# A change to a kernel

A Trainium2 kernel in raw Bass. Each change is traced through the code before it is run; then its result is given, and at the end why.

## The inputs

From the reference program:

~~~python
D_MODEL = 1024
BATCH = 1
SEQ = 256
DEPTH = 2
N_EVEN = (DEPTH + 1) // 2
N_ODD = DEPTH // 2
NORM_EPS = 1e-6
D_FF = 2816
CONV_WIDTH = D_MODEL // 2
CONV_GROUPS = 8
CONV_TAPS = 3
RWKV_WIDTH = D_MODEL - CONV_WIDTH
RWKV_HEAD = 64
RWKV_HEADS = RWKV_WIDTH // RWKV_HEAD
DECAY_RANK = 32
ICLR_RANK = 32
GATE_RANK = 96
RWKV_GN_EPS = 64e-5
RWKV_SHIFT_COLS = 3 * RWKV_WIDTH + DECAY_RANK + ICLR_RANK + GATE_RANK
EVEN_IN = 3 * CONV_WIDTH + RWKV_SHIFT_COLS
_RWKV_SPLITS = (RWKV_WIDTH, 2 * RWKV_WIDTH, 3 * RWKV_WIDTH,
                3 * RWKV_WIDTH + DECAY_RANK, 3 * RWKV_WIDTH + DECAY_RANK + ICLR_RANK)
MLA_HEADS = 8
Q_RANK = 384
KV_RANK = 256
NOPE_DIM = 128
ROPE_DIM = 64
V_DIM = 128
QK_DIM = NOPE_DIM + ROPE_DIM
ODD_IN = Q_RANK + KV_RANK + ROPE_DIM
ROPE_THETA = 10000.0
Q_BLOCK = 128
ATTN_SCALE = QK_DIM ** -0.5
DEPTH_2 = 1
CHUNK = 64
D_CONV = 512
CONV_WIDTH_2 = 31
N_HEADS = 8
HEAD_DIM = 64
D_ATTN = N_HEADS * HEAD_DIM
D_MIX = D_CONV + D_ATTN
EPS = 1e-6
def setup_inputs(seed=0):
    out = dict(first_inputs(seed))
    for name, value in second_inputs(seed + 1).items():
        if name != "x":
            out[name + "_2"] = value
    return out
def setup_inputs(seed=0):
    import zlib
    import numpy as np
    out = dict(_drawn_inputs(seed))
    spreads = {}
    factors = {'rwkv_w_up': 3.009,
     'rwkv_k_k': 4.663,
     'rwkv_k_a': 7.826,
     'rwkv_ln_w': 8.0,
     'rwkv_ln_b': 5.745,
     'mla_q_a_norm': 8.0,
     'mla_kv_a_norm': 8.0,
     'mla_q_norm': 8.0,
     'mla_k_norm': 8.0,
     'ffn1_norm_2': 3.399,
     'conv_b_2': 3.432,
     'conv_ln_b_2': 7.648,
     'out_norm_conv_2': 12.328,
     'ffn2_norm_2': 4.72,
     'mix_norm_2': 3.93,
     'conv_ln_g_2': 4.027,
     'out_norm_attn_2': 8.0}
    for name, (base, spread) in spreads.items():
        noise = np.random.default_rng([zlib.crc32(name.encode()), seed]).standard_normal(out[name].shape)
        drawn = base * np.exp(spread * noise) if base else spread * noise
        out[name] = __import__('jax').numpy.asarray(drawn.astype(out[name].dtype))
    for name, factor in factors.items():
        out[name] = (out[name] * factor).astype(out[name].dtype)
    return out
~~~

## The kernel

This version passes the check below. Parts that the changes do not touch are left out, as marked.

~~~python
from contextlib import ExitStack
import numpy as np
import concourse.bass as bass
from concourse import mybir
F32 = mybir.dt.float32
F32R = mybir.dt.float32r
I32 = mybir.dt.int32
ALU = mybir.AluOpType
ACT = mybir.ActivationFunctionType
X = mybir.AxisListType.X
P = 128
T = 256
D = 1024
KD = D // P
F_FF = 2816
NORM_EPS = 1e-6
GU, DN = 2048, 1024
# ... lines 18 to 38 left out
class Steps:
    def __init__(self, sem, names):
        self.sem, self.value, self.finished = sem, {n: i + 1 for i, n in enumerate(names)}, 0
        assert len(self.value) == len(names)
    def done(self, instruction, name):
        self.finished += 1
        assert self.value[name] == self.finished, (name, self.value[name], self.finished)
        instruction.then_inc(self.sem, 1)
# ... lines 47 to 49 left out
for _name, _n in (("ident", P), ("ones", P), ("head_ones", P), ("inv_freq", ROPE // 2),
# ... lines 51 to 53 left out
    CONST_COLS[_name] = slice(_at, _at + _n)
# ... lines 55 to 86 left out
for _name, _n in (("norms", NORMS * KD), ("conv_w", CONV_TAPS * 4), ("mu", 14), ("a0", 4),
# ... lines 88 to 90 left out
    PARAM_COLS[_name] = slice(_at, _at + _n)
# ... lines 92 to 185 left out
    o = list(rows(a["w_out_2"][0]))
    o = o[4:] + o[:4]
    add(ag[0][0:4], ag[0][4:6])
    add(ag[0][6:8] + k[0:2], k[2:4])
    add(k[4:8], f)
    add(q[0:4], q[4:6])
    add(q[6:8] + ag[1][0:2], ag[1][2:4])
    add(ag[1][4:8], v[0:2])
    add(v[2:6], v[6:8])
    add(o[0:2], o[2:3])
    add(o[3:5], o[5:6])
    add(o[6:7], o[7:8])
    ffn2(a["ffn2_w13_2"], a["ffn2_w2_2"])
    units = np.stack(units)
    return np.ascontiguousarray(units[:, :, :GU]), np.ascontiguousarray(units[:, :, GU:])
def build(nc, units_gu, units_dn, x_in, positions, constants, params, low_rank, final_gain, out, stages=STAGES):
    first_pair, n_units = [], 0
    for kind in stages:
        first_pair.append(n_units // 2)
        n_units += UNITS[kind]
    last_unit = [2 * b + UNITS[k] for b, k in zip(first_pair, stages)]
    with ExitStack() as ctx:
        def sb(name, shape, dt=F32):
            return ctx.enter_context(nc.sbuf_tensor(name, shape, dt))
        def sem(name):
            return ctx.enter_context(nc.semaphore(name))
        raw_gu = sb("raw_gu", [P, 2, GU])
        raw_dn = sb("raw_dn", [P, 2, DN])
        gu_hi, gu_lo = sb("gu_hi", [P, 2, GU], F32R), sb("gu_lo", [P, 2, GU], F32R)
        dn_hi, dn_lo = sb("dn_hi", [P, 2, DN], F32R), sb("dn_lo", [P, 2, DN], F32R)
        x = sb("x", [P, 2, D])
        h_both = sb("h_both", [P, KD, 2, T], F32R)
        h_hi, h_lo = h_both[:, :, 0, :], h_both[:, :, 1, :]
        silu = sb("silu", [P, 2, T])
        act32 = sb("act32", [P, 2, T])
        act_hi, act_lo = sb("act_hi", [P, 2, T], F32R), sb("act_lo", [P, 2, T], F32R)
        sumsq, rstd, rstd_half = sb("sumsq", [P, 2]), sb("rstd", [P, 2]), sb("rstd_half", [P, 2])
        eps_col = sb("eps_col", [P, 3])
        cst = sb("cst", [P, CONSTS])
        par = sb("par", [P, PARAMS])
        lora = sb("lora", [P, 2, RW])
        SLOT = 1032
        arena = sb("arena", [P, 21, SLOT])
        small = sb("small", [P, 64])
        mla_stats = sb("mla_stats", [P, 104])
        xn = arena[:, 19:21, 0:D]
        gain_row = arena[:, 18, 0:D]
        rstd_diag = arena[:, 17, 0:T].rearrange("p (t n) -> p t n", t=2)
        rstd_row = arena[:, 17, T:2 * T]
        banks = ctx.enter_context(nc.psum_tensor("banks", [P, 8, 512], F32))
        def const(name, n=P):
            return cst[0:n, CONST_COLS[name]]
        def pcol(name, i=0, n=P, at=0):
            c = PARAM_COLS[name].start + i
            return par[at:at + n, c:c + 1]
        def c4(s):
            return arena[:, s, 0:4 * T].rearrange("p (j t) -> p j t", j=4)
        def flat(s, n=4 * T, m=P):
            return arena[0:m, s, 0:n]
        ident = const("ident")
        x_loaded = [sem("x_loaded_0"), sem("x_loaded_1")]
        ident_loaded, params_loaded = sem("ident_loaded"), sem("params_loaded")
        consts_loaded, gain_loaded = sem("consts_loaded"), sem("gain_loaded")
        quarters_summed = sem("quarters_summed")
        gu_landed = [sem("gu_landed_0"), sem("gu_landed_1")]
        dn_landed = [sem("dn_landed_0"), sem("dn_landed_1")]
# ... lines 252 to 259 stand in the diff
        xT_ready, h_hi_ready, h_lo_ready = sem("xT_ready"), sem("h_hi_ready"), sem("h_lo_ready")
        diag_ready, half_ready, row_summed, row_ready = (sem(n) for n in ("diag_ready", "half_ready", "row_summed",
                                                                          "row_ready"))
        eps_ready = sem("eps_ready")
        x_ready, stored = sem("x_ready"), sem("stored")
        first_gate_landed, first_gate = [sem("first_gate_landed_0"), sem("first_gate_landed_1")], sem("first_gate")
        ones_loaded, second_gate = sem("ones_loaded"), sem("second_gate")
        final_squares, final_bias, final_root = sem("final_squares"), sem("final_bias"), sem("final_root")
        gained_ready, final_ready = sem("gained_ready"), sem("final_ready")
        last_stored = sem("last_stored")
        GATE_HALF, UP_HALF = slice(0, D), slice(D, 2 * D)
        GATE_PARTS = slice(0, D // 2), slice(D // 2, D)
        def quarter(t, c):
            return x[:, t, c * 512:(c + 1) * 512]
        lo_half = arena[:, 16, 0:4 * T].rearrange("p (u i t) -> p u i t", u=2, i=2)
        def landed(eng, sems, pair, p):
            eng.wait_ge(sems[p], 16 * (pair + 1))
        def count(eng, s, value):
            if not isinstance(value, int) or value > 0:
                eng.wait_ge(s, value)
        def hi_gu(act, pair, p):
            landed(act, gu_landed, pair, p)
            count(act, gu_used, 2 * pair + p - 1)
            nc.scalar.copy(gu_hi[:, p, :], raw_gu[:, p, :]).then_inc(gu_hi_ready, 1)
        def load_dn(eng, pair, p):
            count(eng, dn_lo_ready, 2 * pair + p - 1)
            eng.dma_start(raw_dn[:, p, :], units_dn[bass.ds(2 * pair + p, 1), :, :].rearrange("a p n -> p (a n)")
                          ).then_inc(dn_landed[p], 16)
        def hi_dn(act, pair, p, n=DN):
            landed(act, dn_landed, pair, p)
            count(act, dn_used, 2 * pair + p - 1)
            nc.scalar.copy(dn_hi[:, p, 0:n], raw_dn[:, p, 0:n]).then_inc(dn_hi_ready, 1)
        def lo_gu(dve, pair, p):
            dve.wait_ge(gu_hi_ready, 2 * pair + p + 1)
            nc.vector.tensor_tensor(gu_lo[:, p, :], raw_gu[:, p, :], gu_hi[:, p, :].bitcast(F32),
                                    ALU.subtract).then_inc(gu_lo_ready, 1)
        def lo_dn(dve, pair, p, n=DN):
            dve.wait_ge(dn_hi_ready, 2 * pair + p + 1)
            count(dve, dn_lo_ready, 2 * pair + p)
            nc.vector.tensor_tensor(dn_lo[:, p, 0:n], raw_dn[:, p, 0:n], dn_hi[:, p, 0:n].bitcast(F32),
                                    ALU.subtract).then_inc(dn_lo_ready, 1)
        def lo_dn_pool(pool, pair, p, n=DN):
            pool.wait_ge(dn_hi_ready, 2 * pair + p + 1)
            count(pool, dn_lo_ready, 2 * pair + p)
            nc.gpsimd.tensor_tensor(dn_lo[:, p, 0:n], raw_dn[:, p, 0:n], dn_hi[:, p, 0:n].bitcast(F32),
                                    ALU.subtract).then_inc(dn_lo_ready, 1)
        def three_products(out, left, right, first, last, begun=None):
            pairs = ((left[0], right[0]), (left[0], right[1]), (left[1], right[0]))
            for i, (a, b) in enumerate(pairs):
                ins = nc.tensor.matmul(out, a, b, start=first and i == 0, stop=last and i == 2)
                if begun is not None and i == 0:
                    ins.then_inc(begun, 1)
            return ins
        SEAM = (("hi", 0), ("hi", 1), ("hi", 2), ("lo", 0), ("hi", 3), ("lo", 1), ("lo", 2), ("lo", 3))
        def part_of_h(pe, s, part, b):
            pe.wait_ge(h_hi_ready if part == "hi" else h_lo_ready, 4 * s + b + 1)
            return 2 * b, 2 * b + 1
        def high_products(out, w, h, first):
            nc.tensor.matmul(out, w[0], h, start=first, stop=False)
            return nc.tensor.matmul(out, w[1], h, start=False, stop=False)
        def rstds_before(s):
            return 2 * sum(k != "mla" for k in stages[:s])
        def first_bank(s):
            return 4 if s and stages[s - 1] == "mla" else 0
        def h_hi_act(act, s):
            for b in range(4):
                act.wait_ge(xT_ready, 4 * s + b + 1)
                for i in range(2):
                    k = 2 * b + i
                    ins = nc.scalar.activation(h_hi[:, k, :], banks[:, first_bank(s) + b, i * T:(i + 1) * T], ACT.Copy,
# ... lines 330 to 344 left out
            act.wait_ge(rstd_ready, rstds_before(s) + 1)
            nc.scalar.activation(rstd[:, :], rstd[:, :], ACT.Exp, scale=-0.5).then_inc(rstd_ready, 1)
        def h_lo_dve(dve, s):
            for b in range(4):
                dve.wait_ge(h_hi_ready, 4 * s + b + 1)
                for i in range(2):
                    k = 2 * b + i
                    ins = nc.vector.scalar_tensor_tensor(
                        out=h_lo[:, k, :], in0=banks[:, first_bank(s) + b, i * T:(i + 1) * T],
                        scalar=pcol("norms", s * KD + k),
                        in1=h_hi[:, k, :].bitcast(F32), op0=ALU.mult, op1=ALU.subtract)
                ins.then_inc(h_lo_ready, 1)
        def gained_pe(pe, s):
            order = [(t, b) for t in range(2) for b in range(4)] if s == 0 else [(t, b) for b in range(4) for t in range(2)]
            for t, b in order:
                if s == 0:
                    pe.wait_ge(x_loaded[t], 16)
                elif b % 2 == 0:
                    pe.wait_ge(x_ready, 4 * s - 4 + 2 * t + b // 2 + 1)
                for i in range(2):
                    ins = nc.tensor.transpose(banks[:, first_bank(s) + b, i * T + t * P:i * T + (t + 1) * P],
                                              x[:, t, (2 * b + i) * P:(2 * b + i + 1) * P], ident)
                if t == 1:
                    ins.then_inc(xT_ready, 1)
        def rstd_row_dve(dve, s):
            dve.wait_ge(rstd_ready, rstds_before(s) + 2)
            nc.vector.tensor_scalar(rstd_half[:, :], rstd[:, :], 0.5, None, ALU.mult).then_inc(half_ready, 1)
            for t in range(2):
                ins = nc.vector.tensor_scalar(rstd_diag[:, t, :], ident, rstd[:, t:t + 1], None, ALU.mult)
            ins.then_inc(diag_ready, 1)
        def rstd_row_pe(pe, s):
            if s == 0:
                pe.wait_ge(ones_loaded, 16)
            pe.wait_ge(diag_ready, ffn_index(s) + 1)
            for t in range(2):
                ins = nc.tensor.matmul(banks[:, 7, t * P:(t + 1) * P], const("ones"), rstd_diag[:, t, :], start=True, stop=True)
            ins.then_inc(row_summed, 1)
        def rstd_row_act(act, s):
            act.wait_ge(row_summed, ffn_index(s) + 1)
            nc.scalar.copy(rstd_row, banks[:, 7, 0:T]).then_inc(row_ready, 1)
        def ffn_index(s):
            return sum(k == "ffn" for k in stages[:s])
        def add_to_x(dve, s):
            if s + 1 < len(stages) and stages[s] != "ffn":
                lo_gu(dve, first_pair[s + 1], 0)
            if stages[s] == "ffn":
                dve.wait_ge(half_ready, ffn_index(s) + 1)
            elif stages[s] == "fox":
                wait(dve, FX, "act", "rs_conv")
                wait(dve, FX, "dve", ("attn", 3))
            scale = rstd_half if stages[s] == "ffn" else FST["rs_conv"] if stages[s] == "fox" else None
            for t in range(2):
                for c in range(2):
                    if 2 * t + c < 3:
                        dve.wait_ge(quarters_summed, 3 * s + 2 * t + c + 1)
                    else:
                        dve.wait_ge(gu_used if stages[s] == "even" else dn_used, last_unit[s])
                    nc.vector.scalar_tensor_tensor(
                        out=x[:, t, c * 512:(c + 1) * 512], in0=banks[:, (0 if stages[s] == "mla" else 4) + 2 * t + c, :],
                        scalar=1.0 if scale is None else scale[:, t:t + 1],
                        in1=x[:, t, c * 512:(c + 1) * 512], op0=ALU.mult, op1=ALU.add).then_inc(x_ready, 1)
        FIRST_BOTH, LAST_BOTH = 2, FFN_UNITS - 2
        def both_before(f):
            return f // FFN_UNITS * (LAST_BOTH - FIRST_BOTH + 1) - FIRST_BOTH
        def ffn_act(act, pair, p, f, ahead, both=None, load=True):
            if load:
# ... lines 411 to 423 stand in the diff
            if ahead and both is None:
                hi_gu(act, pair + 1, p)
        FIRST_UP_BANKS = (5, 3)
        SECOND_BANK = 2
        def seam_bank(s):
            return 4 - first_bank(s)
        def ffn_dve(dve, pair, p, f, ahead, both=None, bank=None, up_bank=None):
            if both is None:
                bank = 2 * p if bank is None else bank
                up_bank = bank if up_bank is None else up_bank
                dve.wait_ge(gu_used, 2 * pair + p + 1)
                nc.vector.tensor_tensor(silu[:, p, :], banks[:, bank, 0:T], rstd_row, ALU.mult).then_inc(gate_ready, 1)
                dve.wait_ge(silu_ready, f + 1)
# ... lines 437 to 447 stand in the diff
                dve.wait_ge(silu_ready, f + 1)
                dve.wait_ge(halves_added, 2 * both + 2)
                nc.vector.tensor_tensor(act32[:, p, :], silu[:, p, :], act32[:, p, :], ALU.mult).then_inc(act_ready, 1)
                lo_gu(dve, pair + 1, p)
            dve.wait_ge(act_hi_ready, f + 1)
            nc.vector.tensor_tensor(act_lo[:, p, :], act32[:, p, :], act_hi[:, p, :].bitcast(F32),
                                    ALU.subtract).then_inc(act_lo_ready, 1)
            if ahead and both is None:
                lo_gu(dve, pair + 1, p)
        def ffn_first_up(pe, s):
            pair, bank = first_pair[s], seam_bank(s)
            if s > 0:
                pe.wait_ge(gu_lo_ready, 2 * pair + 1)
            gate, up = banks[:, bank, 0:T], banks[:, FIRST_UP_BANKS[0] if s == 0 else bank, T:2 * T]
            def gate_part(part, b):
                if s == 0 and part == "hi" and b % 2 == 0:
                    pe.wait_ge(first_gate, b + 2)
                for k in part_of_h(pe, s, part, b):
                    w = slice(k * P, (k + 1) * P)
                    if part == "hi":
                        high_products(gate, (gu_hi[:, 0, w], gu_lo[:, 0, w]), h_hi[:, k, :], k == 0)
                    else:
                        nc.tensor.matmul(gate, gu_hi[:, 0, w], h_lo[:, k, :], start=False, stop=k == KD - 1)
            if s == 0:
                for part, b in (("hi", 0), ("hi", 1), ("hi", 2), ("hi", 3), ("lo", 0), ("lo", 1)):
                    gate_part(part, b)
                pe.wait_ge(gu_hi_ready, 1)
                for k in range(KD):
                    w = slice((KD + k) * P, (KD + k + 1) * P)
                    nc.tensor.matmul(up, gu_hi[:, 0, w], h_hi[:, k, :], start=k == 0, stop=False)
                for b in (2, 3):
                    gate_part("lo", b)
                for k in range(KD):
                    w = slice((KD + k) * P, (KD + k + 1) * P)
                    nc.tensor.matmul(up, gu_hi[:, 0, w], h_lo[:, k, :], start=False, stop=False)
                pe.wait_ge(gu_lo_ready, 1)
                for k in range(KD):
                    w = slice((KD + k) * P, (KD + k + 1) * P)
                    ins = nc.tensor.matmul(up, gu_lo[:, 0, w], h_hi[:, k, :], start=False, stop=k == KD - 1)
                ins.then_inc(gu_used, 1)
                return
            for part, b in SEAM:
                gate_part(part, b)
            for k in range(KD):
                w = slice((KD + k) * P, (KD + k + 1) * P)
                ins = three_products(up, (gu_hi[:, 0, w], gu_lo[:, 0, w]), (h_hi[:, k, :], h_lo[:, k, :]),
                                     k == 0, k == KD - 1)
            ins.then_inc(gu_used, 1)
        def high_first(s):
            return s == 0 or stages[s - 1] == "even"
        def second_up_high_first(pe, s):
            pair = first_pair[s]
            for side in range(2):
                if s == 0:
                    pe.wait_ge((second_gate, gu_hi_ready)[side], side + 1)
                else:
                    pe.wait_ge(gu_hi_ready, 2 * pair + 2)
                for k in range(KD):
                    w = slice((side * KD + k) * P, (side * KD + k + 1) * P)
                    sums = banks[:, (SECOND_BANK, FIRST_UP_BANKS[1])[side], side * T:(side + 1) * T]
                    nc.tensor.matmul(sums, gu_hi[:, 1, w], h_hi[:, k, :], start=k == 0, stop=False)
                    nc.tensor.matmul(sums, gu_hi[:, 1, w], h_lo[:, k, :], start=False, stop=False)
            pe.wait_ge(gu_lo_ready, 2 * pair + 2)
            for side in range(2):
                for k in range(KD):
                    w = slice((side * KD + k) * P, (side * KD + k + 1) * P)
                    sums = banks[:, (SECOND_BANK, FIRST_UP_BANKS[1])[side], side * T:(side + 1) * T]
# ... lines 515 to 537 stand in the diff
            for t in range(2):
                tok = slice(t * P, (t + 1) * P)
                for c in range(2):
                    w = slice(c * 512, (c + 1) * 512)
                    ins = three_products(banks[:, 4 + 2 * t + c, :], (act_hi[:, p, tok], act_lo[:, p, tok]),
                                         (dn_hi[:, p, w], dn_lo[:, p, w]), first, last)
                    if last and 2 * t + c < 3:
                        ins.then_inc(quarters_summed, 1)
            ins.then_inc(dn_used, 1)
        def ffn_number(s):
            return FFN_UNITS * sum(k == "ffn" for k in stages[:s])
        HALF = FFN_UNITS // 2
        FINAL_SS, FINAL_BIAS, FINAL_R = small[:, 52:56], small[:, 56:58], small[:, 58:60]
        x_gained = raw_gu[:, 0, 0:512]
        FINAL_X = 4 * len(stages)
        def final_root_act(act, t):
            act.wait_ge(final_bias, t + 1)
            act.wait_ge(final_squares, 2 * t + 2)
            nc.scalar.activation(FINAL_R[:, t:t + 1], FINAL_SS[:, 2 * t + 1:2 * t + 2], ACT.Ln, scale=1.0 / D,
                                 bias=FINAL_BIAS[:, t:t + 1]).then_inc(final_root, 1)
            act.wait_ge(final_root, 2 * t + 1)
            nc.scalar.activation(FINAL_R[:, t:t + 1], FINAL_R[:, t:t + 1], ACT.Exp, scale=-0.5).then_inc(final_root, 1)
        def final_act(act):
            nc.scalar.preload_act_table_set("natural_log_exp_and_others")
            def square(i):
                act.wait_ge(x_ready, FINAL_X - 3 + i)
                nc.scalar.activation(xn[:, i // 2, i % 2 * 512:(i % 2 + 1) * 512], quarter(i // 2, i % 2), ACT.Square,
                                     accum_out=FINAL_SS[:, i:i + 1]).then_inc(final_squares, 1)
            for i in range(3):
                square(i)
            final_root_act(act, 0)
            square(3)
            final_root_act(act, 1)
            act.wait_ge(gained_ready, 1)
            act.wait_ge(final_root, 4)
            nc.scalar.activation(quarter(1, 0), x_gained, ACT.Copy, scale=FINAL_R[:, 1:2]).then_inc(final_ready, 1)
            act.wait_ge(final_ready, 1)
            act.dma_start(out[:, 1, 0:512], quarter(1, 0)).then_inc(last_stored, 16)
            act.wait_ge(last_stored, 16)
        def final_pool(pool):
            for t in range(2):
                pool.wait_ge(final_squares, 2 * t + 1)
                nc.gpsimd.tensor_scalar(FINAL_BIAS[:, t:t + 1], FINAL_SS[:, 2 * t:2 * t + 1], 1.0 / D, NORM_EPS,
                                        ALU.mult, ALU.add).then_inc(final_bias, 1)
        def final_dve(dve):
            dve.wait_ge(gain_loaded, 16)
            dve.wait_ge(x_ready, FINAL_X)
            dve.wait_ge(gu_hi_ready, n_units - 1)
            dve.wait_ge(gu_lo_ready, n_units - 1)
            nc.vector.tensor_tensor(x_gained, quarter(1, 0), gain_row[:, 0:512], ALU.mult).then_inc(gained_ready, 1)
            def scaled(t, c):
                nc.vector.scalar_tensor_tensor(out=quarter(t, c), in0=quarter(t, c), scalar=FINAL_R[:, t:t + 1],
                                               in1=gain_row[:, c * 512:(c + 1) * 512], op0=ALU.mult, op1=ALU.mult
                                               ).then_inc(x_ready, 1)
            dve.wait_ge(final_root, 2)
            scaled(0, 0)
            scaled(0, 1)
            dve.wait_ge(final_root, 4)
            scaled(1, 1)
        def ffn_all_act(act, s):
            b, f = first_pair[s], ffn_number(s)
            if s == 0:
                h_hi_act(act, s)
                landed(act, gu_landed, 0, 0)
                nc.scalar.copy(gu_hi[:, 0, UP_HALF], raw_gu[:, 0, UP_HALF]).then_inc(gu_hi_ready, 1)
                for t in range(2):
# ... lines 604 to 606 left out
                nc.scalar.copy(gu_hi[:, 1, GATE_HALF], raw_gu[:, 1, GATE_HALF]).then_inc(second_gate, 1)
                act.wait_ge(second_gate, 1)
                nc.scalar.copy(gu_hi[:, 1, UP_HALF], raw_gu[:, 1, UP_HALF]).then_inc(gu_hi_ready, 1)
# ... lines 610 to 630 left out
        def ffn_all_dve(dve, s):
            b, f = first_pair[s], ffn_number(s)
            if s == 0:
                for i, part in enumerate(GATE_PARTS):
                    dve.wait_ge(first_gate_landed[i], 16)
                    nc.vector.tensor_copy(gu_hi[:, 0, part], raw_gu[:, 0, part]).then_inc(first_gate, 1)
                    dve.wait_ge(first_gate, 2 * i + 1)
                    nc.vector.tensor_tensor(gu_lo[:, 0, part], raw_gu[:, 0, part], gu_hi[:, 0, part].bitcast(F32),
# ... lines 639 to 643 left out
            else:
                if s == 0:
                    dve.wait_ge(gu_hi_ready, 1)
                    nc.vector.tensor_tensor(gu_lo[:, 0, UP_HALF], raw_gu[:, 0, UP_HALF], gu_hi[:, 0, UP_HALF].bitcast(F32),
                                            ALU.subtract).then_inc(gu_lo_ready, 1)
# ... lines 649 to 678 left out
        def ffn_all_pe(pe, s):
# ... lines 680 to 685 left out
            else:
                ffn_up(pe, b, 1, f + 1, both=False)
# ... lines 688 to 694 left out
            ffn_up(pe, b + 1 + i, 0, f + 2 + 2 * i, both=s + 1 < len(stages))
            ffn_down(pe, b + i, 1, f + 1 + 2 * i, False, False)
            ffn_up(pe, b + 1 + i, 1, f + 3 + 2 * i, both=False)
# ... lines 698 to 709 left out
        def gu_weights(pe, s, u):
            pair, p = unit(s, u)
            pe.wait_ge(gu_lo_ready, 2 * pair + p + 1)
            return lambda a, n: (gu_hi[:, p, a:a + n], gu_lo[:, p, a:a + n])
# ... lines 714 to 717 left out
        def channel_tile(out, w, base, m=P):
            for k in range(KD):
                ins = three_products(out, w(base + k * m, m), (h_hi[:, k, :], h_lo[:, k, :]), k == 0, k == KD - 1)
            return ins
        def part_used(eng, s, u, part):
            eng.wait_ge((gu_used, dn_used)[part], 2 * first_pair[s] + u + 1)
# ... lines 724 to 789 left out
        def rows64(g):
            return slice(64 * g, 64 * g + 64)
        def problem(g, j, m):
            return 8 * g + 2 * j + m
        def chunk_of(n):
            return slice(n * CHUNK, (n + 1) * CHUNK)
        QUADS = [(j, m, g, c) for j in range(4) for m in range(2) for g in range(2) for c in range(2)]
        EV = {}
        if "even" in stages:
            for eng, names in zip(("pe", "act", "dve", "pool"), even_names()):
                EV[eng] = Steps(sem(f"rwkv_{eng}_steps"), names)
        def after(eng, who, name):
            if who == "pe" and name[0] == "tile" and name[1] % 3:
                part_used(eng, stages.index("even"), name[1] // 3, name[1] % 3 - 1)
            else:
                eng.wait_ge(EV[who].sem, EV[who].value[name])
# ... lines 806 to 830 left out
        def even_act(act, s):
            done = EV["act"].done
            cp = nc.scalar.copy
# ... lines 834 to 847 left out
            def copy_a(g, first):
                return cp(ga.rearrange("p (g b q) c -> p g b q c", g=2, b=2)[:, g, :, :, CHUNK:P],
                          two(first)[:, :, 0:256].rearrange("p b (q c) -> p b q c", c=CHUNK))
# ... lines 851 to 991 left out
            def conv_hi(a, b):
                for j in range(a, b):
                    after(act, "dve", ("y_conv", j))
                    done(cp(h_hi[:, j, :], c4(YC)[:, j, :]), ("conv_hi", j))
# ... lines 996 to 1007 left out
            for j in range(4):
                after(act, "dve", ("gated", j))
                done(cp(h_hi[:, 4 + j, :], c4(YS)[:, j, :]), ("y_hi", j))
# ... lines 1011 to 1015 left out
        def even_dve(dve, s):
# ... lines 1017 to 1204 left out
            for some in ((0, 1, 2), (3,)):
# ... lines 1206 to 1209 left out
                for j in some:
                    after(dve, "act", ("conv_hi", j))
                    done(tt(h_lo[:, j, :], c4(YC)[:, j, :], h_hi[:, j, :].bitcast(F32), ALU.subtract), ("conv_lo", j))
# ... lines 1213 to 1216 left out
            def y_lo(j):
                after(dve, "act", ("y_hi", j))
                done(tt(h_lo[:, 4 + j, :], y[:, j, :], h_hi[:, 4 + j, :].bitcast(F32), ALU.subtract), ("y_lo", j))
# ... lines 1220 to 1235 left out
        def even_pe(pe, s):
# ... lines 1237 to 1247 left out
            def tile(i, ks=range(KD)):
# ... lines 1249 to 1253 left out
                for k in ks:
                    ins = three_products(tile_place(i), w((DN if place == 1 else 0) + k * m, m), (h_hi[:, k, :], h_lo[:, k, :]),
                                         k == 0, k == KD - 1)
                if ks[-1] == KD - 1:
                    if place == 0:
                        done(ins, ("tile", i))
                    else:
                        ins.then_inc((gu_used, dn_used)[place - 1], 1)
                return ins
            def low_rank(name, first, a, b, i):
                for j in range(4):
                    ins = mm(banks[:, first + j // 2, (j % 2) * T:(j % 2 + 1) * T], lora[a:b, i, j * P:(j + 1) * P],
                             low(a, b, i), start=True, stop=True)
                done(ins, name)
            def over_heads(name, slot, first):
                for b in range(2):
                    ins = mm(banks[:, first + b, :], const("head_ones"), arena[:, slot, b * 512:(b + 1) * 512],
# ... lines 1271 to 1321 left out
            for part, b in SEAM:
                for k in part_of_h(pe, s, part, b):
                    hi, lo = w(k * P, P)
                    if part == "hi":
                        high_products(tile_place(0), (hi, lo), h_hi[:, k, :], k == 0)
                    else:
                        ins = mm(tile_place(0), hi, h_lo[:, k, :], start=False, stop=k == KD - 1)
# ... lines 1329 to 1419 left out
            U, W = slice(0, CHUNK), slice(CHUNK, P)
# ... lines 1421 to 1479 left out
            def row(k):
# ... lines 1481 to 1484 left out
                for t in range(2):
                    for c in range(2):
                        ins = three_products(banks[:, 4 + 2 * t + c, :],
                                             (h_hi[:, k, t * P:(t + 1) * P], h_lo[:, k, t * P:(t + 1) * P]),
# ... lines 1489 to 1492 left out
                if place:
                    ins.then_inc((gu_used, dn_used)[place - 1], 1)
                elif k == KD - 1:
                    ins.then_inc(gu_used, 1)
# ... lines 1497 to 1503 left out
        BLOCKS_Q = (slice(0, P), slice(P, 3 * P))
        def wait(eng, S, who, name):
            eng.wait_ge(S[who].sem, S[who].value[name])
        def stage_steps(kind, names):
            if kind not in stages:
                return {}
            return {eng: Steps(sem(f"{kind}_{eng}_steps"), n) for eng, n in names.items()}
# ... lines 1511 to 1572 left out
        positions_loaded = sem("positions_loaded")
# ... lines 1574 to 1579 left out
        def mla_pool_done(pool):
            def done(ins, name):
                MS["pool"].done(ins, name)
                pool.wait_ge(MS["pool"].sem, MS["pool"].finished)
# ... lines 1584 to 1676 left out
        def mla_act(act, s):
            done = MS["act"].done
            cp = nc.scalar.copy
# ... lines 1680 to 1693 left out
            def hi_c(blocks, bank, at, gain):
                for i, j in enumerate(blocks):
                    ins = nc.scalar.activation(h_hi[:, j, :], banks[:, bank, (at + i) * T:(at + i + 1) * T], ACT.Copy,
# ... lines 1697 to 1726 left out
            def inverse_roots(n, g, bias):
# ... lines 1728 to 1733 left out
                both = of_heads[f"rs_{n}"][:, g, :, :]
                done(nc.scalar.activation(both, both, ACT.Exp, scale=-0.5), (f"rs_{n}", g))
# ... lines 1736 to 1767 left out
            def outputs(g, i):
                wait(act, MS, "pe", ("o", g, i))
                k = 4 * g + 2 * i
                done(cp(h_hi[:, k:k + 2, :], banks[:, k, :].rearrange("p (h t) -> p h t", h=2)), ("hi", g, i))
# ... lines 1772 to 1823 left out
        def mla_dve(dve, s):
# ... lines 1825 to 1840 left out
            def lo_c(blocks, bank, gain):
                for i, j in enumerate(blocks):
                    ins = stt(out=h_lo[:, j, :], in0=banks[:, bank, i * T:(i + 1) * T], scalar=gain[i],
                              in1=h_hi[:, j, :].bitcast(F32), op0=ALU.mult, op1=ALU.subtract)
# ... lines 1845 to 1889 left out
            def shifts(g, i):
                wait(dve, MS, "pe", ("scores", g, i))
                heads = slice(2 * i, 2 * i + 2)
# ... lines 1893 to 1901 left out
            def normalized(g, i):
                wait(dve, MS, "act", ("exp", g, i))
                heads = slice(2 * i, 2 * i + 2)
# ... lines 1905 to 1912 left out
            def outputs(g, i):
                wait(dve, MS, "act", ("hi", g, i))
                k = 4 * g + 2 * i
                done(tt(h_lo[:, k:k + 2, :], banks[:, k, :].rearrange("p (h t) -> p h t", h=2),
                        h_hi[:, k:k + 2, :].bitcast(F32), ALU.subtract), ("lo", g, i))
# ... lines 1918 to 1951 left out
        def mla_pe(pe, s):
            done = MS["pe"].done
            mm = nc.tensor.matmul
            tokens = lambda t: slice(t * P, (t + 1) * P)
            gained_pe(pe, s)
            def block(k, t):
                return h_hi[:, k, tokens(t)], h_lo[:, k, tokens(t)]
            def project(bank, k, w, base, n, first, last):
                for t in range(2):
                    ins = three_products(banks[:, bank + t, 0:n], block(k, t), w(base, n), k == first, k == last)
# ... lines 1962 to 1975 left out
            ins.then_inc(gu_used, 1)
# ... lines 1977 to 1999 left out
            ins.then_inc(gu_used, 1)
            def up(out, blocks, t, w, n, first=True, last=True):
                for i, (k, base) in enumerate(blocks):
                    ins = three_products(out, block(k, t), w(base, n), first and i == 0, last and i == len(blocks) - 1)
# ... lines 2004 to 2014 left out
            up(banks[:, 5, :], ((0, 0), (1, 512)), 1, w, 512).then_inc(gu_used, 1)
# ... lines 2016 to 2027 left out
            ins.then_inc(gu_used, 1)
# ... lines 2029 to 2050 left out
            def scores(g):
                wait(pe, MS, "act", ("kT", g, 1))
                wait(pe, MS, "dve", ("qT", g, 1))
                blocks_ = ((0, slice(0, P), BLOCKS_Q[0]), (1, slice(0, T), BLOCKS_Q[1]))
# ... lines 2055 to 2074 left out
            ins.then_inc(gu_used, 1)
# ... lines 2076 to 2105 left out
            def out_row(k, w, base, split=False):
                for t in range(2):
                    if split and t == 1:
                        wait(pe, MS, "dve", ("lo", 0, 1))
                    for c in range(2):
                        ins = three_products(banks[:, 2 * t + c, :], block(k, t), w(base + c * 512, 512), k == 0, k == KD - 1)
# ... lines 2112 to 2116 left out
            out_row(0, gu_weights(pe, s, 5), 2 * n, True).then_inc(gu_used, 1)
# ... lines 2118 to 2120 left out
            out_row(3, w, D).then_inc(gu_used, 1)
# ... lines 2122 to 2127 left out
            out_row(6, w, D).then_inc(gu_used, 1)
# ... lines 2129 to 2147 left out
        fox_mask, select_r = (act_hi[:, :, :].rearrange("p a t -> p (a t)")[:, c] for c in (slice(0, 3 * P), slice(3 * P, 3 * P + 8)))
        fox_ident, c_rows = (act_lo[:, :, :].rearrange("p a t -> p (a t)")[:, c] for c in (slice(0, P), slice(P, 4 * P)))
# ... lines 2150 to 2186 left out
        fox_consts, fox_mask_ready = sem("fox_consts"), sem("fox_mask_ready")
# ... lines 2188 to 2218 left out
        def fox_act(act, s):
            done = FX["act"].done
            cp = nc.scalar.copy
# ... lines 2222 to 2270 left out
            def outputs(g):
                wait(act, FX, "pe", ("o", g))
                for jj in range(2):
                    j = 2 * g + jj
                    done(nc.scalar.activation(h_hi[:, 4 + j, :], banks[:, (6, 4)[g] + jj, 0:T], ACT.Copy,
# ... lines 2276 to 2347 left out
            for j in range(4):
                wait(act, FX, "act", ("silu", j // 2, j % 2))
                done(nc.scalar.activation(h_hi[:, j, :], z_ch[:, j, :], ACT.Copy, scale=pcol("out_conv", j)), ("hi_conv", j))
# ... lines 2351 to 2357 left out
        def fox_dve(dve, s):
# ... lines 2359 to 2371 left out
            def taps(i, first, last):
                for tap in range(first, last):
# ... lines 2374 to 2381 left out
            def shifts(g, i):
                wait(dve, FX, "pe", ("scores", g, i))
                heads = slice(2 * i, 2 * i + 2)
# ... lines 2385 to 2391 left out
            def reciprocals(g, i):
                wait(dve, FX, "act", ("exp", g, i))
                heads = slice(2 * i, 2 * i + 2)
                done(nc.vector.reciprocal(softmax_cols(g, "max")[:, heads, :], softmax_cols(g, "sum")[:, heads, :]),
                     ("recip", g, i))
            def outputs(g):
                for jj in range(2):
                    j = 2 * g + jj
                    wait(dve, FX, "act", ("hi_attn", j))
                    done(stt(out=h_lo[:, 4 + j, :], in0=banks[:, (6, 4)[g] + jj, 0:T], scalar=pcol("out_attn", j),
                             in1=h_hi[:, 4 + j, :].bitcast(F32), op0=ALU.mult, op1=ALU.subtract), ("lo_attn", j))
# ... lines 2403 to 2479 left out
            for j in range(4):
                wait(dve, FX, "act", ("hi_conv", j))
                done(stt(out=h_lo[:, j, :], in0=z_ch[:, j, :], scalar=pcol("out_conv", j), in1=h_hi[:, j, :].bitcast(F32),
# ... lines 2483 to 2492 left out
        def fox_pe(pe, s):
            done = FX["pe"].done
            mm = nc.tensor.matmul
            tokens = lambda t: slice(t * P, (t + 1) * P)
            gained_pe(pe, s)
            def block(k, t):
                return h_hi[:, k, tokens(t)], h_lo[:, k, tokens(t)]
            def project(bank, ks, w, base, n=512):
                for i, k in enumerate(ks):
                    for t in range(2):
                        ins = three_products(banks[:, bank + t, 0:n], block(k, t), w(base + i * n, n), k == 0, k == KD - 1)
# ... lines 2504 to 2535 left out
            ins.then_inc(gu_used, 1)
# ... lines 2537 to 2540 left out
            project(6, (0, 1), w, 1024).then_inc(gu_used, 1)
            turn_u(0)
            project(6, (2, 3), dn(1), 0).then_inc(dn_used, 1)
            project(6, (4, 5, 6, 7), gu(2), 0).then_inc(gu_used, 1)
# ... lines 2545 to 2551 left out
            project(4, (2, 3), w, 1024).then_inc(gu_used, 1)
# ... lines 2553 to 2561 left out
            project(6, (0, 1), w, 1024).then_inc(gu_used, 1)
# ... lines 2563 to 2565 left out
            def scores(g):
                for i in range(2):
# ... lines 2568 to 2575 left out
                    for q, keys, cols in ((0, slice(0, P), slice(0, P)), (1, slice(0, T), slice(P, 3 * P))):
# ... lines 2577 to 2597 left out
            def out_row(first_bank_, k, w, base, first, last):
                for t in range(2):
                    for c in range(2):
                        ins = three_products(banks[:, first_bank_ + 2 * t + c, :], block(k, t), w(base + c * 512, 512),
                                             first, last)
# ... lines 2603 to 2612 left out
            project(6, (4, 5, 6, 7), gu(5), 0).then_inc(gu_used, 1)
# ... lines 2614 to 2620 left out
            project(4, (4, 5), w, 1024).then_inc(gu_used, 1)
# ... lines 2622 to 2633 left out
            out_row(0, 5, w, D, False, False).then_inc(gu_used, 1)
# ... lines 2635 to 2666 left out
            out_row(4, 0, w, D, True, False).then_inc(gu_used, 1)
# ... lines 2668 to 2673 left out
            out_row(4, 2, gu(9), 0, False, False).then_inc(gu_used, 1)
# ... lines 2675 to 2679 left out
        def _(sp):
            for t in range(2):
                sp.dma_start(x[:, t, :], x_in[:, t, :]).then_inc(x_loaded[t], 16)
            def load_gu(pair, p):
                count(sp, gu_lo_ready, 2 * pair + p - 1)
# ... lines 2685 to 2695 left out
            def gate_and_up(first, end):
                with sp.Fori(first, end) as pair:
                    load_gu(pair, 0)
                    load_gu(pair, 1)
            for s, (kind, base) in enumerate(zip(stages, first_pair)):
                end = base + UNITS[kind] // 2
                if s == 0:
                    gate_and_up(1, 5)
                    rest = slice(CONST_COLS["ones"].stop, CONSTS)
# ... lines 2705 to 2801 left out
~~~

## The check

Each version is built for the chip and then run in the instruction-level simulator with its race detector on. The run must end, and the outputs must be finite and agree with the reference within bounds. A version can fail by a data race, a semaphore race, a deadlock, NaN or inf, wrong values, a read of memory that it has not written, or a refusal by the build. The simulator fills memory that was never written with NaN and refuses most reads of bytes that still belong to an earlier tile.

## Change 1, to the kernel above

~~~diff
--- before.py
+++ after.py
@@ -252,8 +252,8 @@
         gu_hi_ready, gu_lo_ready = sem("gu_hi_ready"), sem("gu_lo_ready")
         dn_hi_ready, dn_lo_ready = sem("dn_hi_ready"), sem("dn_lo_ready")
         gu_used, dn_used = sem("gu_used"), sem("dn_used")
-        gate_ready, gate_summed, lo_copied, halves_added = (sem(n) for n in ("gate_ready", "gate_summed", "lo_copied",
-                                                                             "halves_added"))
+        gate_ready, half_summed, gate_summed, lo_copied, halves_added = (
+            sem(n) for n in ("gate_ready", "half_summed", "gate_summed", "lo_copied", "halves_added"))
         silu_ready, act_ready = sem("silu_ready"), sem("act_ready")
         act_hi_ready, act_lo_ready = sem("act_hi_ready"), sem("act_lo_ready")
         squares_ready, rstd_ready = sem("squares_ready"), sem("rstd_ready")
@@ -411,13 +411,13 @@
                 load_dn(act, pair + p, 1 - p)
             hi_dn(act, pair, p)
             if both is not None:
-                act.wait_ge(gate_summed, both + 1)
+                act.wait_ge(half_summed, 2 * both + 1)
                 nc.scalar.copy(lo_half[:, p, 0, :], banks[:, 2 * p, T:2 * T]).then_inc(lo_copied, 1)
+                act.wait_ge(half_summed, 2 * both + 2)
+                nc.scalar.copy(lo_half[:, p, 1, :], banks[:, 2 * p + 1, T:2 * T]).then_inc(lo_copied, 1)
             act.wait_ge(gate_ready, f + 1)
             nc.scalar.activation(silu[:, p, :], silu[:, p, :], ACT.Silu).then_inc(silu_ready, 1)
             if both is not None:
-                act.wait_ge(gu_used, 2 * pair + p + 1)
-                nc.scalar.copy(lo_half[:, p, 1, :], banks[:, 2 * p + 1, T:2 * T]).then_inc(lo_copied, 1)
                 hi_gu(act, pair + 1, p)
             act.wait_ge(act_ready, f + 1)
             nc.scalar.copy(act_hi[:, p, :], act32[:, p, :]).then_inc(act_hi_ready, 1)
@@ -437,11 +437,13 @@
                 nc.vector.tensor_tensor(act32[:, p, :], silu[:, p, :], banks[:, up_bank, T:2 * T],
                                         ALU.mult).then_inc(act_ready, 1)
             else:
+                dve.wait_ge(gate_summed, both + 1)
                 dve.wait_ge(lo_copied, 2 * both + 1)
                 nc.vector.tensor_tensor(silu[:, p, :], banks[:, 2 * p, 0:T], lo_half[:, p, 0, :],
                                         ALU.add).then_inc(halves_added, 1)
                 dve.wait_ge(halves_added, 2 * both + 1)
                 nc.vector.tensor_tensor(silu[:, p, :], silu[:, p, :], rstd_row, ALU.mult).then_inc(gate_ready, 1)
+                dve.wait_ge(gu_used, 2 * pair + p + 1)
                 dve.wait_ge(lo_copied, 2 * both + 2)
                 nc.vector.tensor_tensor(act32[:, p, :], banks[:, 2 * p + 1, 0:T], lo_half[:, p, 1, :],
                                         ALU.add).then_inc(halves_added, 1)
@@ -515,23 +517,39 @@
                     ins = nc.tensor.matmul(sums, gu_lo[:, 1, w], h_hi[:, k, :], start=False, stop=k == KD - 1)
             ins.then_inc(gu_used, 1)
         def ffn_up(pe, pair, p, f, both=True):
+            if both:
+                ffn_up_joined(pe, pair, p, f)
+                return
             pe.wait_ge(gu_lo_ready, 2 * pair + p + 1)
             count(pe, act_ready, f - 1)
             for side in range(2):
                 for k in range(KD):
                     w = slice((side * KD + k) * P, (side * KD + k + 1) * P)
-                    if both:
-                        nc.tensor.matmul(banks[:, 2 * p + side, :], gu_hi[:, p, w],
-                                         h_both[:, k, :, :].rearrange("p i t -> p (i t)"), start=k == 0, stop=False)
-                        ins = nc.tensor.matmul(banks[:, 2 * p + side, 0:T], gu_lo[:, p, w], h_hi[:, k, :], start=False,
-                                               stop=k == KD - 1)
-                    else:
-                        ins = three_products(banks[:, 2 * p, side * T:(side + 1) * T],
-                                             (gu_hi[:, p, w], gu_lo[:, p, w]), (h_hi[:, k, :], h_lo[:, k, :]),
-                                             k == 0, k == KD - 1)
-                if both and side == 0:
-                    ins.then_inc(gate_summed, 1)
+                    ins = three_products(banks[:, 2 * p, side * T:(side + 1) * T],
+                                         (gu_hi[:, p, w], gu_lo[:, p, w]), (h_hi[:, k, :], h_lo[:, k, :]),
+                                         k == 0, k == KD - 1)
             ins.then_inc(gu_used, 1)
+        def high_weights(p, side, first=True):
+            for k in range(KD):
+                w = slice((side * KD + k) * P, (side * KD + k + 1) * P)
+                ins = nc.tensor.matmul(banks[:, 2 * p + side, :], gu_hi[:, p, w],
+                                       h_both[:, k, :, :].rearrange("p i t -> p (i t)"), start=first and k == 0,
+                                       stop=not first and k == KD - 1, skip_group_check=not first)
+            return ins
+        def low_weights(p, side, first=False):
+            for k in range(KD):
+                w = slice((side * KD + k) * P, (side * KD + k + 1) * P)
+                ins = nc.tensor.matmul(banks[:, 2 * p + side, 0:T], gu_lo[:, p, w], h_hi[:, k, :], start=first and k == 0,
+                                       stop=not first and k == KD - 1, skip_group_check=first)
+            return ins
+        def ffn_up_joined(pe, pair, p, f):
+            pe.wait_ge(gu_hi_ready, 2 * pair + p + 1)
+            count(pe, act_ready, f - 1)
+            high_weights(p, 0).then_inc(half_summed, 1)
+            high_weights(p, 1).then_inc(half_summed, 1)
+            pe.wait_ge(gu_lo_ready, 2 * pair + p + 1)
+            low_weights(p, 0).then_inc(gate_summed, 1)
+            low_weights(p, 1).then_inc(gu_used, 1)
         def ffn_down(pe, pair, p, f, first, last):
             pe.wait_ge(dn_lo_ready, 2 * pair + p + 1)
             pe.wait_ge(act_lo_ready, f + 1)
~~~

### Trace

1. Hunks in order.
 - Hunk 1 adds semaphore `half_summed`.
 - Hunk 2 (`ffn_act`): the ScalarE copy of `banks[:, 2 * p, T:2 * T]` now waits `half_summed` at `2 * both + 1`. The copy of `banks[:, 2 * p + 1, T:2 * T]` moves ahead of Silu, waits `2 * both + 2`, and loses its `gu_used` wait.
 - Hunk 3 (`ffn_dve`) adds VectorE waits on `gate_summed` and `gu_used`.
 - Hunk 4 sends `both` units to `ffn_up_joined`: high weights over banks 2p and 2p+1 at 512 columns, then low weights over columns 0:T of each bank.

2. Semaphore values. Each joined unit on PE increments `half_summed` twice, `gate_summed` once and `gu_used` once. For both=0, ScalarE waits 1 and 2, and VectorE waits `gate_summed` 1. For both=5, the waits are 11, 12 and 6. `gate_summed` keeps its old one-per-unit numbering, so the unchanged index `both` still fits. Only PE increments `half_summed`, and it does so in program order, since matmuls complete in order. Each value has a single meaning, and no clear is printed.

3. Could the moved copy deadlock? Take unit f=4, p=0. Its high passes need `gu_hi_ready` at `2 * pair + 1`. ScalarE produces that in unit 2's `hi_gu(act, pair + 1, p)`, before it reaches unit 4's `half_summed` wait. `count(pe, act_ready, f - 1)` asks for 3, meaning units 0 to 2 are finished. ScalarE and VectorE finish unit 2 without unit 4. The low passes need VectorE's `lo_gu` from unit 2's step. No cycle appears.

4. Does `hi_gu` lose protection along with the removed `gu_used` wait? Inside it, `count(act, gu_used, 2 * pair + p - 1)` is called with pair+1, giving `2 * pair + p + 1`. That is exactly the removed value, so `gu_hi[:, p, :]` is still overwritten only after the unit's low group.

5. `lo_half[:, p, 1, :]` is written earlier now. Its previous reader is VectorE's add for unit f-2, which precedes that unit's `act_ready`. ScalarE's step f-2 contains `act.wait_ge(act_ready, f + 1)` in its own numbering. The old reader has therefore finished. Buffer slots 0 and 1 use disjoint columns.

6. PE now starts before `gu_lo_ready`. Are its inputs written? `gu_hi` is covered by `gu_hi_ready`. `h_both` was fully waited for through `part_of_h` in the seam unit, earlier on PE. `gu_lo` is read only after `pe.wait_ge(gu_lo_ready, 2 * pair + p + 1)`. Reuse of banks 2p and 2p+1 rests on `act_ready` at f-1. For a joined predecessor, VectorE had waited `lo_copied` at `2 * both + 2`, so the ScalarE copies are covered too.

7. Arithmetic. `high_weights` sets start only at k=0, over 512 columns. Columns 0:T receive hi·h_hi and columns T:2T receive hi·h_lo. `low_weights` uses start=False, so it adds lo·h_hi to 0:T where the bits are set. The two halves then sum to the same three products as before. Columns T:2T are complete after the high pass, so the copied values are right. `skip_group_check` is False in every call made here. The ScalarE read now comes before the stop matmul. The Trainium skill says a synchronised read in the middle of a group is allowed by the hardware.

8. Is that read kept apart from PE's later writes? Take p=0, both=0.
 - PE: eight matmuls on bank 0, `half_summed`=1; eight on bank 1, `half_summed`=2; the wait for `gu_lo_ready`; eight low matmuls writing `banks[:, 0, 0:T]`; then eight writing `banks[:, 1, 0:T]`.
 - ScalarE: after 1 it reads `banks[:, 0, T:2T]`; after 2 it reads `banks[:, 1, T:2T]`.
 - The bytes differ, 0:256 against 256:512, but the bank and all four quadrants coincide.
 - The PSUM page of the Trainium skill says a TensorE write and a ScalarE read in one bank and quadrant at once collide even at disjoint columns, with no arbitration.

9. What would order the bank 0 pair? PE could wait on `lo_copied`, or on something later on ScalarE. Its waits before the low passes are `gu_hi_ready` for this pair, `act_ready` at f-1 and `gu_lo_ready` for this pair. All three are satisfied by steps of unit f-2 or earlier. None follows this unit's copy. ScalarE can still be in unit f-1's `hi_gu` or in this unit's `hi_dn`, waiting on `landed(act, dn_landed, pair, p)`, while PE reaches the low passes. The old code had no such pair: bank 0 was copied after `gate_summed`, when PE had moved to bank 1, and bank 1 after `gu_used`.

10. The bank 1 pair is also unordered. Copy 2 is released by `half_summed`=2, and PE separates it from bank 1's low writes only by the wait for `gu_lo_ready` and the eight bank 0 low matmuls, each 256 columns. That is a timing margin and no wait on the copy. The middle unit (p=1, banks 2 and 3) and the last joined unit repeat both pairs.

11. VectorE reads. The bank 2p add waits `gate_summed` and `lo_copied` at `2 * both + 1`, so PE's and ScalarE's uses of that bank are over. PE may be writing bank 2p+1 then, which is another bank. The bank 2p+1 add waits `gu_used` and `lo_copied` at `2 * both + 2`. Both adds are closed by the two new waits.

12. Weighing. Counts, buffer reuse and arithmetic hold. The fault is the unordered pair of a ScalarE read of `banks[:, 2 * p (+ 1), T:2 * T]` and PE's low-weight write of columns 0:T in the same bank, first met in the first joined unit. Its certainty depends on whether the detector judges by bank or by bytes. Usual durations leave some slack, so a check of bytes alone or of actual overlap could miss it. The forecast is a PSUM bank conflict reported as a data race.

Verdict before the run: it fails with a data race (chance of passing: 35 in 100).

### Result

The version failed with a data race.

~~~text
PsumBankConflict: PSUM bank conflict (core 0): Activation READ(banks) and the earlier PE WRITE(banks) both use PSUM bank 0, partitions 0-31, and nothing orders them: the earlier instruction is PE instruction #150 and engine Activation is only synchronized with PE instructions through #134.
Prior Instruction I-4379 :  PE Matmult out=[dt.float32@banks_set:[[4096, 128], [1, 256]]] in=[dt.float32r@h_both_set+3584:[[4096, 128], [1, 256]], dt.float32r@gu_lo_set+896:[[4096, 128], [1, 128]]] start_tensor_calc=False stop_tensor_calc=True tile_size=(128, 128) tile_position=(0, 0)  update:S[gate_summed]++1
Current Instruction I-835 : ACT TensorCopy wait:S[half_summed]>=R[Activation_tmp_832] out=[dt.float32@arena_set+16512:[[21672, 128], [1, 256]]] in=[dt.float32@banks_set+256:[[4096, 128], [1, 256]]]  update:S[lo_copied]++1
~~~

## Trying a fix

Steps 8 to 10 found this: Activation's I-835 copy of columns 256:512 and PE's I-4379, the last bank 0 low matmul (PE #150), share PSUM bank 0. Activation is synchronized only through #134. PE needs `lo_copied` waits before both low passes, with joined-unit numbering carried across stages.

~~~diff
--- before.py
+++ after.py
@@ -407,4 +407,5 @@
         def both_before(f):
             return f // FFN_UNITS * (LAST_BOTH - FIRST_BOTH + 1) - FIRST_BOTH
+        joined_shift = [0]
         def ffn_act(act, pair, p, f, ahead, both=None, load=True):
             if load:
@@ -549,5 +550,8 @@
             high_weights(p, 1).then_inc(half_summed, 1)
             pe.wait_ge(gu_lo_ready, 2 * pair + p + 1)
+            both = f + joined_shift[0]
+            pe.wait_ge(lo_copied, 2 * both + 1)
             low_weights(p, 0).then_inc(gate_summed, 1)
+            pe.wait_ge(lo_copied, 2 * both + 2)
             low_weights(p, 1).then_inc(gu_used, 1)
         def ffn_down(pe, pair, p, f, first, last):
@@ -696,4 +700,5 @@
                     lo_dn_pool(pool, b + i, p)
         def ffn_all_pe(pe, s):
+            joined_shift[0] = both_before(ffn_number(s)) - ffn_number(s)
             b, f = first_pair[s], ffn_number(s)
             gained_pe(pe, s)
~~~

Each low pass now follows ScalarE's copy from its bank, which needs only the high passes and work of earlier units, so no cycle appears. For the first joined unit f=2, the shift -2 gives waits 1 and 2. The risk is the index in later stages: it likely matches what the left-out ScalarE callers pass, but a mismatch would deadlock or race. Another hidden bank conflict is less likely. Chance of passing: 84 in 100.

The patched version stopped with an error in the simulator.

~~~text
RuntimeError: Attempt to read from psum tensor banks but that data is in the middle of an accumulation group. 
~~~

### A second try, on top of the first

The first try's bank conflict is gone; a fault it hid shows. The message, which names no instruction, refuses a read of `banks` inside an open accumulation group. That fits the moved copies: `half_summed` follows `high_weights(p, side)`, whose `first=True` keeps `stop` False, so the bank's group stays open until `low_weights` stops it, yet `lo_copied` now puts both copies before that. Before the change, they followed the stop. Each high pass must close its group, and the low pass must not continue a closed one. The copy frees columns T:2T, so the low products start their own group there; the start clears bits, not the sums in 0:T. VectorE then adds that half separately, one PSUM input per instruction, making four `halves_added` steps per unit. Both banks need this; the group check stays active.

~~~diff
--- before.py
+++ after.py
@@ -443,5 +443,8 @@
                 nc.vector.tensor_tensor(silu[:, p, :], banks[:, 2 * p, 0:T], lo_half[:, p, 0, :],
                                         ALU.add).then_inc(halves_added, 1)
-                dve.wait_ge(halves_added, 2 * both + 1)
+                dve.wait_ge(halves_added, 4 * both + 1)
+                nc.vector.tensor_tensor(silu[:, p, :], silu[:, p, :], banks[:, 2 * p, T:2 * T],
+                                        ALU.add).then_inc(halves_added, 1)
+                dve.wait_ge(halves_added, 4 * both + 2)
                 nc.vector.tensor_tensor(silu[:, p, :], silu[:, p, :], rstd_row, ALU.mult).then_inc(gate_ready, 1)
                 dve.wait_ge(gu_used, 2 * pair + p + 1)
@@ -449,6 +452,9 @@
                 nc.vector.tensor_tensor(act32[:, p, :], banks[:, 2 * p + 1, 0:T], lo_half[:, p, 1, :],
                                         ALU.add).then_inc(halves_added, 1)
+                dve.wait_ge(halves_added, 4 * both + 3)
+                nc.vector.tensor_tensor(act32[:, p, :], act32[:, p, :], banks[:, 2 * p + 1, T:2 * T],
+                                        ALU.add).then_inc(halves_added, 1)
                 dve.wait_ge(silu_ready, f + 1)
-                dve.wait_ge(halves_added, 2 * both + 2)
+                dve.wait_ge(halves_added, 4 * both + 4)
                 nc.vector.tensor_tensor(act32[:, p, :], silu[:, p, :], act32[:, p, :], ALU.mult).then_inc(act_ready, 1)
                 lo_gu(dve, pair + 1, p)
@@ -531,16 +537,16 @@
                                          k == 0, k == KD - 1)
             ins.then_inc(gu_used, 1)
-        def high_weights(p, side, first=True):
+        def high_weights(p, side):
             for k in range(KD):
                 w = slice((side * KD + k) * P, (side * KD + k + 1) * P)
                 ins = nc.tensor.matmul(banks[:, 2 * p + side, :], gu_hi[:, p, w],
-                                       h_both[:, k, :, :].rearrange("p i t -> p (i t)"), start=first and k == 0,
-                                       stop=not first and k == KD - 1, skip_group_check=not first)
+                                       h_both[:, k, :, :].rearrange("p i t -> p (i t)"), start=k == 0,
+                                       stop=k == KD - 1)
             return ins
-        def low_weights(p, side, first=False):
+        def low_weights(p, side):
             for k in range(KD):
                 w = slice((side * KD + k) * P, (side * KD + k + 1) * P)
-                ins = nc.tensor.matmul(banks[:, 2 * p + side, 0:T], gu_lo[:, p, w], h_hi[:, k, :], start=first and k == 0,
-                                       stop=not first and k == KD - 1, skip_group_check=first)
+                ins = nc.tensor.matmul(banks[:, 2 * p + side, T:2 * T], gu_lo[:, p, w], h_hi[:, k, :], start=k == 0,
+                                       stop=k == KD - 1)
             return ins
         def ffn_up_joined(pe, pair, p, f):
~~~

Every read of a joined bank now follows a stopped group, and 0:T survives the second start, as in the non-joined units that pack gate and up sums into one bank. The four additions are chained at 4 * both + 1 to 4 * both + 4. Remaining risks are a left-out user of `halves_added`, the later stages' `lo_copied` index, or another fault hidden so far. These look moderate, so passing is likely. Chance of passing: 85 in 100.

The patched version passed the check.

The pass shows both refusals gone and the copies still ahead of the low passes; it was not run on a chip. The patch cures the bank conflict, but in both banks of a joined unit it no longer adds the low products to the high ones in PSUM: VectorE makes two more additions per joined unit. The first forecast's "needs only the high passes and work of earlier units" is false: `hi_dn(act, pair, p)` precedes the copies, so the low passes also wait for this unit's down weights. The shift rests on left-out callers.

## Why change 1 failed

The deciding rule, from the Trainium skill's PSUM page, is that accesses of two engines go by bank and quadrant. Before the change `gate_summed` and `gu_used` released each copy after PE's last matmul into its bank. On a chip the page gives `PSUM_COLLISION` and mostly wrong data for such a read when the two overlap in time, disjoint columns included. A chip can therefore be harmed; not run.

The second fault has another rule: the simulator refuses a read of `banks` while its accumulation group is open. With the `lo_copied` waits alone, both copies come after `start` and before `stop`. The same page says that the hardware allows a synchronised read of a partial sum, so this refusal alone shows no harm on a chip. The `stop` flag changes nothing in the hardware, so this second part of the patch answers only the check; on a chip the `lo_copied` waits are what removes the bank conflict. The patch closes the group of the high products and lets the low products start their own. That second start clears the bank's written-bits and leaves the data in 0:T, which no later matmul of the unit accumulates onto.

The trace in hindsight. Step 9 decided the first fault: PE's waits before the low passes, namely `gu_hi_ready`, `act_ready` at f-1 and `gu_lo_ready`, follow nothing in this unit's copy. Step 8 named the bank and the columns. The values 1 and 2 for both=0, and 11, 12 and 6 for both=5, recount correctly. So does `hi_gu`'s inner wait, 2(pair+1)+p-1 = 2·pair+p+1.

The result settles the doubt of step 12: for accesses of two engines to PSUM, the detector judges by bank and quadrant, not bytes. The bank 1 pair of step 10 was not reported; the patched version orders it too, through `lo_copied` at `2 * both + 2`.

Step 7 saw that the ScalarE read now comes before the stop matmul and answered with what the hardware allows. The check is stricter, and the first try met it. Step 6 relied on the seam unit's waits, whose call is partly left out, and step 3 on ScalarE order within `ffn_all_act`, also left out.

To carry over. When a wait on a PSUM read is moved to an earlier matmul, list every later matmul into that same bank and quadrant, whatever its columns, and find the PE wait that holds it behind the read. Then see whether the accumulation group is closed where the read now stands, since the check can refuse a read that the hardware allows.
